# A change to a kernel

A Trainium2 kernel in Tile for eight cores. Each change is traced through the code before it is run; then its result is given, and at the end why.

## The inputs

From the reference program:

~~~python
D_MODEL = 1024
BATCH = 1
SEQ = 1024
DEPTH = 1
HEAD_DIM = 64
MIX_WIDTH = D_MODEL
ATTN_WIDTH = MIX_WIDTH // 2
FOURIER_WIDTH = MIX_WIDTH - ATTN_WIDTH
N_FOURIER_GROUPS = FOURIER_WIDTH // HEAD_DIM
N_Q_HEADS = ATTN_WIDTH // HEAD_DIM
Q_PER_KV = 4
N_KV_HEADS = N_Q_HEADS // Q_PER_KV
KV_WIDTH = N_KV_HEADS * HEAD_DIM
IN_PROJ_WIDTH = FOURIER_WIDTH + ATTN_WIDTH + 2 * KV_WIDTH
WINDOW = 128
BLOCK = 128
N_BUCKETS = 32
MAX_DISTANCE = 128
N_EXPERTS = 16
CAPACITY_FACTOR = 2
D_EXPERT = 1024
N_ADA = 6
EPS = 1e-6
kernel_name = "hybrid_fourier_window_gqa_ec_moe_block"
_drawn_inputs = setup_float32
def setup_float32(seed: int = 0) -> dict:
    key = jax.random.key(0)
    ks = jax.random.split(key, 18)
    f32 = jnp.float32
    nrm = lambda k, shape, s: jax.random.normal(k, shape, f32) * s
    L, D = DEPTH, D_MODEL
    return {
        "x": nrm(ks[0], (BATCH, SEQ, D), 1.0),
        "c": nrm(ks[1], (BATCH, D), 1.0),
        "rel_bias": nrm(ks[2], (N_BUCKETS, N_Q_HEADS), 0.5),
        "w_ada": nrm(ks[3], (L, D, N_ADA * D), 0.5 * D ** -0.5),
        "b_ada": nrm(ks[4], (L, N_ADA * D), 0.02),
        "norm_mix_g": 1.0 + nrm(ks[5], (L, D), 0.02),
        "norm_ffn_g": 1.0 + nrm(ks[6], (L, D), 0.02),
        "w_in": nrm(ks[7], (L, D, IN_PROJ_WIDTH), D ** -0.5),
        "w_fourier": nrm(ks[8], (L, N_FOURIER_GROUPS, HEAD_DIM, HEAD_DIM), HEAD_DIM ** -0.5),
        "b_fourier": nrm(ks[9], (L, N_FOURIER_GROUPS, HEAD_DIM), 0.02),
        "q_norm_g": 1.0 + nrm(ks[10], (L, HEAD_DIM), 0.02),
        "k_norm_g": 1.0 + nrm(ks[11], (L, HEAD_DIM), 0.02),
        "sink": nrm(ks[12], (L, N_Q_HEADS), 1.0),
        "w_out": nrm(ks[13], (L, MIX_WIDTH, D), MIX_WIDTH ** -0.5),
        "w_router": nrm(ks[14], (L, D, N_EXPERTS), D ** -0.5),
        "w_gate": nrm(ks[15], (L, N_EXPERTS, D, D_EXPERT), D ** -0.5),
        "w_up": nrm(ks[16], (L, N_EXPERTS, D, D_EXPERT), D ** -0.5),
        "w_down": nrm(ks[17], (L, N_EXPERTS, D_EXPERT, D), D_EXPERT ** -0.5),
    }
def setup_float32(seed=0):
    import zlib
    import numpy as np
    out = dict(_drawn_inputs(seed))
    spreads = {}
    factors = {'rel_bias': 4.848,
     'b_ada': 3.583,
     'norm_mix_g': 8.0,
     'norm_ffn_g': 8.0,
     'b_fourier': 8.0,
     'q_norm_g': 8.0,
     'k_norm_g': 8.0,
     'sink': 8.0}
    for name, (base, spread) in spreads.items():
        noise = np.random.default_rng([zlib.crc32(name.encode()), seed]).standard_normal(out[name].shape)
        drawn = base * np.exp(spread * noise) if base else spread * noise
        out[name] = __import__('jax').numpy.asarray(drawn.astype(out[name].dtype))
    for name, factor in factors.items():
        out[name] = (out[name] * factor).astype(out[name].dtype)
    return out
def setup_inputs():
    return {k: jnp.asarray(v).astype(jnp.bfloat16) for k, v in setup_float32(0).items()}
~~~

## The kernel

This version passes the check below. Parts that the changes do not touch are left out, as marked.

~~~python
import numpy as np
from concourse import bass, mybir
from concourse.libnrt import PhysicalAddress, get_dma_mask_from_physical, logical_to_physical_core_id
A = mybir.AluOpType
AF = mybir.ActivationFunctionType
AX = mybir.AxisListType
BF = mybir.dt.bfloat16
F16 = mybir.dt.float16
F32 = mybir.dt.float32
ALL8 = ("core_a", "core_b", "hbm")
NEG = -1e30
EPS = 1e-6
SYNC = mybir.DependencyInfo(mybir.DependencyClass.Sync, mybir.DependencyReason.DATA)
I32 = mybir.dt.int32
U32 = mybir.dt.uint32
LANES = 8
GROUP = [list(range(8))]
def input_shard_spec():
    return {
        "w_gate": (None, ALL8, None, None),
        "w_up": (None, ALL8, None, None),
        "w_down": (None, ALL8, None, None),
    }
# ... lines 24 to 34 left out
    dc = np.zeros((128, 256), np.float16)
    for h in range(2):
        s = slice(64 * h, 64 * h + 64)
        dc[s, s] = np.cos(a6) / 8
# ... lines 39 to 52 left out
def kernel(tc, ins, outs):
# ... lines 54 to 60 left out
    scr = nc.dram_tensor("bias_rows", [8, 512], BF)
    xn_d = [nc.dram_tensor(f"xn_rows{h}", [1024, 512], F16) for h in range(2)]
    parts = [nc.dram_tensor(f"part_rows{c}", [1024, 256], BF) for c in range(4)]
    V, S, G, T, Y = nc.vector, nc.scalar, nc.gpsimd, nc.tensor, nc.sync
    def after(later, earlier):
        tc.add_manual_dep(later.ins, earlier.ins.name, SYNC, reason="keep the DMA engines free for an exchange")
        return later
    order = tc.manual_schedule(engines={mybir.EngineType.PE, mybir.EngineType.SP, mybir.EngineType.DVE, mybir.EngineType.Activation, mybir.EngineType.Pool})
    with tc.sbuf_pool(name="keep", bufs=1) as keep, tc.psum_pool(name="ps", bufs=4) as pp, \
            tc.psum_pool(name="pt", bufs=2) as ptt, tc.psum_pool(name="ph", bufs=2) as phh, order:
        def bank(dt=F32):
            return pp.tile([128, 512 if dt == F32 else 1024], dt, name="ps")
        def tbank(dt=F32):
            return ptt.tile([128, 512 if dt == F32 else 1024], dt, name="pt")
        def hbank(dt=F32):
            return phh.tile([128, 512 if dt == F32 else 1024], dt, name="ph")
        wg = [keep.tile([128, 8, 1024], BF, name=f"wg{e}") for e in range(2)]
        wu = [keep.tile([128, 8, 1024], BF, name="wu0"), None]
        xn_v = [t[:, :].rearrange("(r p) c -> p r c", p=128) for t in xn_d]
        x1 = keep.tile([128, 1024], F32, name="x1")
        g2b = keep.tile([128, 1024], F32, name="g2b")
        aff_r = keep.tile([128, 8, 3], F32, name="aff_r")
        modA_all = keep.tile([128, 8, 2], F32, name="modA_all")
        modB_all = keep.tile([128, 8, 4], F32, name="modB_all")
        u_all = keep.tile([128, 8, 512], F16, name="u_all")
        G2 = keep.tile([128, 8], F32, name="G2")
        mod16 = keep.tile([128, 32], F16, name="mod16")
        id16 = keep.tile([128, 128], F16, name="id16")
        idbf = keep.tile([128, 128], BF, name="idbf")
        id32 = keep.tile([128, 128], F32, name="id32")
        flip = keep.tile([128, 128], BF, name="flip")
        iota = keep.tile([128, 128], F16, name="iota")
        pidx = keep.tile([128, 1], F32, name="pidx")
        eps = keep.tile([128, 1], F32, name="eps")
        ones16 = keep.tile([128, 8], F16, name="ones16")
        half16 = keep.tile([128, 1], F16, name="half16")
        meta = keep.tile([128, 8, 2, 3], F16, name="meta")
        code = keep.tile([128, 8, 2], I32, name="code")
        modA = modA_all[:].rearrange("p r j -> p (r j)")
        modB = modB_all[:].rearrange("p r j -> p (r j)")
        def diag_like(t, pattern_step, base, op, cm):
            V.memset(t[:], 1.0)
            G.affine_select(out=t[:], in_=t[:], compare_op=op, fill=0.0, base=base,
                            pattern=[[pattern_step, 128]], channel_multiplier=cm)
        one_cm = tc.sbuf_pool(name="one", bufs=1)
        rot_cm = tc.sbuf_pool(name="rot", bufs=3)
        with tc.collective(replica_groups=GROUP, shared_outs=[modA_all[:], modB_all[:], u_all[:], aff_r[:]] + [t[:, :] for t in xn_d], sems=6) as cc, \
                one_cm as one, rot_cm as rot:
            w_in = ins["w_in"][0].rearrange("(k p) e -> p k e", p=128)
            win = one.tile([128, 8, 1280], BF, name="win")
            Y.dma_start(out=win[:, 0:2, 512:1024], in_=w_in[:, 0:2, 512:1024])
            c8 = one.tile([128, 8], BF, name="c8")
            S.dma_start(out=c8[:], in_=ins["c"][0].rearrange("(p k) -> p k", p=128))
            gmix = one.tile([32, 128], BF, name="gmix")
# ... lines 115 to 118 left out
            wadaA = one.tile([128, 8, 256], BF, name="wadaA")
            Y.dma_start(out=wadaA[:], in_=w_ada[:, :, bass.ds(pid * 256, 256)])
            badaA = one.tile([1, 256], BF, name="badaA")
            Y.dma_start(out=badaA[:], in_=ins["b_ada"][:, bass.ds(pid * 256, 256)])
            xt = one.tile([128, 3, 1024], BF, name="xt")
# ... lines 124 to 126 left out
            rb = one.tile([33, 8], BF, name="rb")
            V.memset(rb[32:33], NEG)
            S.dma_start(out=rb[0:32], in_=ins["rel_bias"][:, :])
            oh = one.tile([33, 512], F16, name="oh")
            S.dma_start(out=oh[:], in_=oh_d[:, :])
            small = one.tile([32, 128], BF, name="small")
            V.memset(small[:], 0.0)
            brow = one.tile([8, 512], BF, name="brow")
            diag_like(id16, -1, 0, A.is_equal, 1)
            diag_like(idbf, -1, 0, A.is_equal, 1)
            diag_like(flip, 1, -127, A.is_equal, 1)
            diag_like(id32, -1, 0, A.is_equal, 1)
            G.iota(iota[:], pattern=[[1, 128]], base=0, channel_multiplier=0, allow_small_or_imprecise_dtypes=True)
            G.iota(pidx[:], pattern=[[0, 1]], base=0, channel_multiplier=1, allow_small_or_imprecise_dtypes=True)
            V.memset(ones16[:], 1.0)
            V.memset(half16[:], 0.5)
            G.iota(code[:], pattern=[[-256, 8], [0, 2]], base=2046, channel_multiplier=-2)
            V.memset(eps[:], EPS)
            G.iota(meta[:, :, :, 0], pattern=[[128, 8], [0, 2]], base=0, channel_multiplier=1, allow_small_or_imprecise_dtypes=True)
            G.dma_start(out=small[8:16], in_=ins["norm_ffn_g"][0].rearrange("(k p) -> k p", p=128))
            G.dma_start(out=small[16:20], in_=ins["b_fourier"][0].rearrange("(k g) d -> k (g d)", g=2))
            for row, name in ((20, "q_norm_g"), (21, "k_norm_g")):
                G.dma_start(out=small[row:row + 1].rearrange("o (h c) -> o h c", h=2), in_=ins[name][:, :].unsqueeze(1).to_broadcast([1, 2, 64]))
            wf = one.tile([128, 4, 128], BF, name="wf")
            V.memset(wf[:], 0.0)
            def keep_warm(where, n=512):
                T.matmul(where[:, 0:n], lhsT=idbf[:], rhs=idbf[:].unsqueeze(1).to_broadcast([128, 4, 128])[:, 0:n // 128], start=True, stop=True)
            def rsqrt(dst, src, scale):
                S.activation(out=dst, in_=src, func=AF.Ln, scale=scale, bias=eps[:])
                S.activation(out=dst, in_=dst, func=AF.Exp, scale=-0.5)
            wps0 = tbank()
            for _ in range(6):
                keep_warm(wps0)
            ce = one.tile([128, 8], F32, name="ce")
            V.tensor_scalar(out=ce[:], in0=c8[:], scalar1=-1.0, scalar2=80.0, op0=A.mult, op1=A.min)
            S.activation(out=ce[:], in_=ce[:], func=AF.Exp)
            V.tensor_scalar_add(ce[:], ce[:], 1.0)
            V.reciprocal(ce[:], ce[:])
            ca = one.tile([128, 8], F16, name="ca")
            V.tensor_tensor(out=ca[:], in0=ce[:], in1=c8[:], op=A.mult)
            bps = tbank()
            T.matmul(bps[0:8, :], lhsT=rb[:], rhs=oh[:], start=True, stop=True)
            S.copy(brow[:], bps[0:8, :])
            Y.dma_start(out=scr[:, :], in_=brow[:])
            def modulate(w, b, n, me):
                mps = hbank()
                for k in range(8):
                    for j in range(n):
                        T.matmul(mps[:, j:j + 1], lhsT=w[:, k, j * 128:j * 128 + 128], rhs=ca[:, k:k + 1],
                                 start=(k == 0 and j == 0), stop=False, skip_group_check=True)
                for j in range(n):
                    T.matmul(mps[:, j:j + 1], lhsT=b[:, j * 128:j * 128 + 128], rhs=ones16[0:1, 0:1], start=False, stop=True, skip_group_check=True)
                return V.tensor_copy(me[:], mps[:, 0:n])
            modA_me = one.tile([128, 2], F32, name="modA_me")
            gate1 = modulate(wadaA, badaA, 2, modA_me)
            inc = cc.remote_dma_broadcast_einops(modA_all[:], modA_me[:], remote_sem=cc.sems[0], repeat="R p j -> S p R j")
            cc.wait_inc(cc.sems[0], inc, acquire=[modA_all[:]])
            for _ in range(3):
                keep_warm(wps0)
            xss = one.tile([128, 3], F32, name="xss")
            xrs = one.tile([128, 3], F32, name="xrs")
            dg = one.tile([128, 3, 128], F16, name="dg")
            hT = one.tile([128, 8, 384], F16, name="hT")
            G1 = one.tile([128, 8], F32, name="G1")
            def norm(t):
                junk = rot.tile([128, 1024], BF, name="junk")
                if t < 2:
                    S.activation(out=junk[:], in_=xt[:, t], func=AF.Square, accum_out=xss[:, t:t + 1])
                else:
                    V.scalar_tensor_tensor(out=junk[:], in0=xt[:, t], scalar=1.0, in1=xt[:, t], op0=A.mult, op1=A.mult, accum_out=xss[:, t:t + 1])
            def factor(t):
                rsqrt(xrs[:, t:t + 1], xss[:, t:t + 1], 1.0 / 1024)
            def diag(t):
                V.tensor_scalar(out=dg[:, t], in0=id16[:], scalar1=xrs[:, t:t + 1], scalar2=None, op0=A.mult)
            def turn_x(t):
                tb = [bank(), bank()]
                for d in range(8):
                    T.matmul(tb[d % 2][:, d // 2 * 128:d // 2 * 128 + 128], lhsT=xt[:, t, d * 128:(d + 1) * 128], rhs=dg[:, t], start=True, stop=True)
                return tb
            def shape(t, tb):
                for d in range(8):
                    src, dst = tb[d % 2][:, d // 2 * 128:d // 2 * 128 + 128], hT[:, d, t * 128:(t + 1) * 128]
                    if d % 2:
                        S.activation(out=dst, in_=src, func=AF.Identity, scale=G1[:, d:d + 1], bias=modA[:, d:d + 1])
                    else:
                        V.tensor_scalar(out=dst, in0=src, scalar1=G1[:, d:d + 1], scalar2=modA[:, d:d + 1], op0=A.mult, op1=A.add)
# ... lines 213 to 222 left out
            vecg = one.tile([128, 8], F32, name="vecg")
# ... lines 224 to 234 left out
            bias = one.tile([128, 8, 386], BF, name="bias")
            Y.dma_start(out=bias[:, :, 0:384], in_=bass.AP(scr[:, :].tensor, 0, [[1, 128], [512, 8], [1, 384]]))
            sink = one.tile([128, 8], BF, name="sink")
            Y.dma_start(out=sink[:], in_=ins["sink"][0].partition_broadcast(128))
            edge = one.tile([128, 2], F32, name="edge")
            Y.dma_start(out=edge[:], in_=edge_d[bass.ds(pid, 1), :].to_broadcast([128, 2]))
            cs = one.tile([128, 8, 256], F16, name="cs")
            Y.dma_start(out=cs[:].rearrange("p k c -> p (k c)"), in_=cs_d[bass.ds(pid, 1), :, :].rearrange("o p c -> (o p) c"))
            dc = one.tile([128, 256], F16, name="dc")
# ... lines 244 to 248 left out
            vec = one.tile([128, 32], F32, name="vec")
            qk_g = one.tile([128, 1], F32, name="qk_g")
            v_sb = one.tile([128, 3, 128], F16, name="v_sb")
            kT = one.tile([128, 386], F16, name="kT")
            kss = one.tile([128, 14], F32, name="kss")
            kn = one.tile([128, 3, 128], F16, name="kn")
            sqk = one.tile([128, 3, 128], F32, name="sqk")
            sqq = one.tile([128, 512], F32, name="sqq")
            u_me = one.tile([128, 512], F16, name="u_me")
            qpair = one.tile([128, 4, 2, 64], F16, name="qpair")
            qT = one.tile([128, 4, 128], F16, name="qT")
# ... lines 260 to 279 left out
            S.square(sqk[:, 2:3], ksrc[1][:, 0:1, 0:128])
            V.tensor_reduce(out=kss[:, 0:6], in_=sqk[:].rearrange("p t (h c) -> p (t h) c", c=64), op=A.add, axis=AX.X)
            rsqrt(kss[:, 0:6], kss[:, 0:6], 1.0 / 64)
            qtp = tbank(F16)
            for i in range(4):
                T.transpose(qtp[:, i * 128:(i + 1) * 128], qpair[:, i].rearrange("p k c -> p (k c)"), id16[:])
            V.tensor_scalar(out=qT[:], in0=qtp[:, 0:512].rearrange("p (i q) -> p i q", i=4), scalar1=qk_g[:], scalar2=None, op0=A.mult)
            for b, n in ((0, 2), (1, 1)):
                V.tensor_tensor(out=kn[:, 2 * b:2 * b + n].rearrange("p t (h c) -> p t h c", h=2), in0=ksrc[b][:, 0:n, 0:128].rearrange("p t (h c) -> p t h c", h=2),
                                in1=kss[:, 4 * b:4 * b + 2 * n].rearrange("p (t h) -> p t h", t=n).unsqueeze(3).to_broadcast([128, n, 2, 64]), op=A.mult)
            V.tensor_scalar(out=bias[:, :, 0:128], in0=bias[:, :, 0:128], scalar1=edge[:, 0:1], scalar2=None, op0=A.add)
            V.tensor_scalar(out=bias[:, :, 256:384], in0=bias[:, :, 256:384], scalar1=edge[:, 1:2], scalar2=None, op0=A.add)
            V.tensor_copy(bias[:, :, 384:386], sink[:].unsqueeze(2).to_broadcast([128, 8, 2]))
            V.memset(kT[:, 384:386], 0.0)
            ups = hbank()
            ktp = tbank(F16)
            for d in range(8):
                if d == 7:
                    for t in range(3):
                        T.transpose(ktp[:, t * 128:(t + 1) * 128], kn[:, t], id16[:])
                T.matmul(ups[:], lhsT=hT[:, d, 128:256], rhs=win[:, d, 0:512], start=(d == 0), stop=(d == 7))
            S.copy(kT[:, 0:384], ktp[:, 0:384])
            gate2 = S.copy(u_me[:], ups[:])
            for b, n in ((0, 2), (1, 1)):
                S.copy(v_sb[:, 2 * b:2 * b + n], ksrc[b][:, 0:n, 128:256])
            inc = cc.remote_dma_broadcast_einops(u_all[:], u_me[:], remote_sem=cc.sems[1], repeat="R p c -> S p R c")
            cc.wait_inc(cc.sems[1], inc, acquire=[u_all[:]])
            wr = one.tile([128, 8, 16], BF, name="wr")
            after(Y.dma_start(out=wr[:], in_=ins["w_router"][0].rearrange("(k p) e -> p k e", p=128)), gate2)
            badaB = one.tile([1, 512], BF, name="badaB")
            Y.dma_start(out=badaB[:], in_=ins["b_ada"][:, bass.ds(pid * 512 + 2048, 512)])
            wadaB = one.tile([128, 8, 512], BF, name="wadaB")
            Y.dma_start(out=wadaB[:], in_=w_ada[:, :, bass.ds(pid * 512 + 2048, 512)])
            wout = one.tile([128, 8, 1024], BF, name="wout")
            w_out = ins["w_out"][0].rearrange("(k p) e -> p k e", p=128)
            for q in range(2):
                Y.dma_start(out=wout[:, 2 * q:2 * q + 2], in_=w_out[:, 2 * q:2 * q + 2])
            ab = one.tile([128, 4, 256], F16, name="ab")
            for ct in range(0, 4, 2):
                fps = tbank()
                for c in range(2):
                    T.matmul(fps[:, c * 256:c * 256 + 128], lhsT=dc[:, 0:128], rhs=wf[:, ct + c], start=True, stop=True)
                    T.matmul(fps[:, c * 256 + 128:c * 256 + 256], lhsT=dc[:, 128:256], rhs=wf[:, ct + c], start=True, stop=True)
                S.copy(ab[:, ct:ct + 2].rearrange("p a b -> p (a b)"), fps[:])
            nm = one.tile([128, 8], F32, name="nm")
            den = one.tile([128, 8], F32, name="den")
            yps = hbank()
            prs, lpss = {}, {}
            yT = one.tile([128, 8, 128], F16, name="yT")
            cu = one.tile([128, 4, 256], F16, name="cu")
            def spread(h):
                lpss[h] = bank()
                T.matmul(lpss[h][:, 0:386], lhsT=flip[:], rhs=bias[:, h], start=True, stop=False)
            def logits(h):
                kv, i = h // 4, h % 4
                lo = slice(64 * kv, 64 * kv + 64)
                lps = lpss.pop(h)
                T.matmul(lps[:, 0:386], lhsT=qT[lo, i], rhs=kT[lo, :], start=False, stop=True)
                V.tensor_reduce(out=nm[:, h:h + 1], in_=lps[:, 0:385], op=A.max, axis=AX.X, negate=True)
                prs[h] = rot.tile([128, 386], F16, name="pr", bufs=5)
                S.activation(out=prs[h][:, 0:385], in_=lps[:, 0:385], func=AF.Exp, bias=nm[:, h:h + 1], accum_out=den[:, h:h + 1])
            def weigh(h):
                kv = h // 4
                lo = slice(64 * kv, 64 * kv + 64)
                ptp = tbank(F16)
                for t in range(3):
                    T.transpose(ptp[:, t * 128:(t + 1) * 128], prs[h][:, t * 128:(t + 1) * 128], id16[:])
                pT = rot.tile([128, 384], F16, name="pT", bufs=4)
                if h % 2:
                    S.copy(pT[:], ptp[:, 0:384])
                else:
                    V.tensor_copy(pT[:], ptp[:, 0:384])
                return pT, lo
            def mix(h, pT, lo):
                for t in range(3):
                    T.matmul(yps[:, h * 64:(h + 1) * 64], lhsT=pT[:, t * 128:(t + 1) * 128], rhs=v_sb[:, t, lo], start=(t == 0), stop=(t == 2))
            dbanks = {}
            def fourier(ct):
                if ct % 2 == 0:
                    dbanks[ct // 2] = hbank()
                dps = dbanks[ct // 2][:, (ct % 2) * 256:(ct % 2) * 256 + 256]
                for r in range(8):
                    T.matmul(dps, lhsT=u_all[:, r, ct * 128:(ct + 1) * 128], rhs=cs[:, r], start=(r == 0), stop=(r == 7))
                if ct % 2:
                    S.copy(cu[:, ct - 1:ct + 1], dbanks[ct // 2][:].rearrange("p (a b) -> p a b", a=2))
            g1b = one.tile([128, 1024], F32, name="g1b")
            rbase = one.tile([128, 16], F32, name="rbase")
            wrs = one.tile([128, 8, 16], F16, name="wrs")
            def across(dst, base, half, where, copy):
                for i in range(4):
                    col = base + half * 4 + i
                    T.matmul(where[:, i * 128:(i + 1) * 128], lhsT=mod16[:, col:col + 1].to_broadcast([128, 128]), rhs=id16[:], start=True, stop=True)
                copy(dst[:, half * 512:(half + 1) * 512], where[:])
            held = {}
            modB_me = one.tile([128, 4], F32, name="modB_me")
            for h in range(2):
                spread(h)
            for h in range(13):
                if h < 8:
                    logits(h)
                if h + 2 < 8:
                    spread(h + 2)
                if 0 <= h - 3 < 8:
                    held[h - 3] = weigh(h - 3)
                if 0 <= h - 5 < 8:
                    mix(h - 5, *held[h - 5])
                if h in (5, 6, 7, 8):
                    fourier(h - 5)
            gateB = modulate(wadaB, badaB, 4, modB_me)
            inc = cc.remote_dma_broadcast_einops(modB_all[:], modB_me[:], remote_sem=cc.sems[5], repeat="R p j -> S p R j")
            cc.wait_inc(cc.sems[5], inc, acquire=[modB_all[:]])
            for q in range(2, 4):
                after(Y.dma_start(out=wout[:, 2 * q:2 * q + 2], in_=w_out[:, 2 * q:2 * q + 2]), gateB)
            gsrc = ins["w_gate"][0, 0].rearrange("(k p) f -> p k f", p=128)
            for q in range(4):
                Y.dma_start(out=wg[0][:, 2 * q:2 * q + 2], in_=gsrc[:, 2 * q:2 * q + 2])
            usrc = ins["w_up"][0, 0].rearrange("(k p) f -> p k f", p=128)
            for q in range(2):
                Y.dma_start(out=wu[0][:, 2 * q:2 * q + 2], in_=usrc[:, 2 * q:2 * q + 2])
            V.reciprocal(den[:], den[:])
            ya = one.tile([128, 512], F16, name="ya")
            V.tensor_tensor(out=ya[:].rearrange("p (h c) -> p h c", h=8), in0=yps[:].rearrange("p (h c) -> p h c", h=8),
                            in1=den[:].unsqueeze(2).to_broadcast([128, 8, 64]), op=A.mult)
            fps = tbank()
            for ct in range(4):
                yfp = fps[:, ct * 128:(ct + 1) * 128]
                T.matmul(yfp, lhsT=ab[:, ct, 0:128], rhs=cu[:, ct, 0:128], start=True, stop=False)
                T.matmul(yfp, lhsT=ab[:, ct, 128:256], rhs=cu[:, ct, 128:256], start=False, stop=True)
            ytp = tbank(F16)
            for i in range(4):
                T.transpose(ytp[:, i * 128:(i + 1) * 128], ya[:, i * 128:(i + 1) * 128], id16[:])
            S.copy(yT[:, 4:8], ytp[:, 0:512].rearrange("p (i q) -> p i q", i=4))
            V.tensor_tensor(out=yT[:, 0:4], in0=fps[:].rearrange("p (a b) -> p a b", a=4), in1=vec[:, 16:20].unsqueeze(2).to_broadcast([128, 4, 128]), op=A.add)
            xss2 = one.tile([128, 4], F32, name="xss2")
            x1h = one.tile([128, 1024], F16, name="x1h")
            xtp = tbank(F16)
            xn2T = one.tile([128, 1024], F16, name="xn2T")
            rps = hbank()
            def send(c):
                inc = cc.remote_dma_broadcast_einops(xn_v[c], x1h[:, c * 512:(c + 1) * 512], remote_sem=cc.sems[3 + c], repeat="R p c -> S p R c")
                cc.wait_inc(cc.sems[3 + c], inc, acquire=[xn_v[c]])
            def turn(c):
                for d in (2 * c, 2 * c + 1):
                    T.transpose(xtp[:, d * 128:(d + 1) * 128], x1h[:, d * 128:(d + 1) * 128], id16[:])
                if c % 2:
                    sl = slice((c - 1) * 256, (c + 1) * 256)
                    V.tensor_copy(xn2T[:, sl], xtp[:, sl])
            opss = [bank() for _ in range(4)]
            for c in range(4):
                for ct in range(4):
                    T.matmul(opss[c][:, 0:256], lhsT=yT[:, ct], rhs=wout[:, ct, c * 256:c * 256 + 256], start=(ct == 0), stop=False)
            V.scalar_tensor_tensor(out=G2[:], in0=modB[:, 16:24], scalar=1.0, in1=vec[:, 8:16], op0=A.add, op1=A.mult)
            V.tensor_copy(mod16[:], modB)
            V.tensor_tensor(out=wrs[:], in0=wr[:], in1=G2[:].unsqueeze(2).to_broadcast([128, 8, 16]), op=A.mult)
            for half in range(2):
                across(g1b, 0, half, hbank(), S.copy)
            bps2 = tbank()
            for d in range(8):
                T.matmul(bps2[:, 0:16], lhsT=mod16[:, 8 + d:9 + d].to_broadcast([128, 128]), rhs=wr[:, d], start=(d == 0), stop=(d == 7))
            V.tensor_copy(rbase[:], bps2[:, 0:16])
            for c in range(4):
                sl = slice(c * 256, c * 256 + 256)
                ops = opss[c]
                for ct in (4, 5, 6, 7):
                    T.matmul(ops[:, 0:256], lhsT=yT[:, ct], rhs=wout[:, ct, sl], start=False, stop=(ct == 7))
                V.tensor_tensor(out=x1[:, sl], in0=ops[:, 0:256], in1=g1b[:, sl], op=A.mult)
                V.tensor_tensor(out=x1[:, sl], in0=x1[:, sl], in1=xt[:, 1, sl], op=A.add)
                S.activation(out=x1h[:, sl], in_=x1[:, sl], func=AF.Copy, scale=xrs[:, 1:2])
                junk = rot.tile([128, 1024], BF, name="junk")
                S.activation(out=junk[:, 0:256], in_=x1h[:, sl], func=AF.Square, accum_out=xss2[:, c:c + 1])
                if c == 1:
                    send(0)
                if c:
                    turn(c - 1)
            turn(3)
            for d in range(8):
                T.matmul(rps[:, 0:16], lhsT=xn2T[:, d * 128:(d + 1) * 128], rhs=wrs[:, d], start=(d == 0), stop=(d == 7))
            g2ps = [bank(), bank()]
            ss2 = one.tile([128, 1], F32, name="ss2")
            eps2 = one.tile([128, 1], F32, name="eps2")
            V.scalar_tensor_tensor(out=eps2[:], in0=xrs[:, 1:2], scalar=EPS, in1=xrs[:, 1:2], op0=A.mult, op1=A.mult)
            V.tensor_reduce(out=ss2[:], in_=xss2[:], op=A.add, axis=AX.X)
            S.activation(out=ss2[:], in_=ss2[:], func=AF.Ln, scale=1.0 / 1024, bias=eps2[:])
            S.activation(out=ss2[:], in_=ss2[:], func=AF.Exp, scale=-0.5)
            rmx = one.tile([128, 1], F32, name="rmx")
            rsum = one.tile([128, 1], F32, name="rsum")
            lg = one.tile([128, 16], F32, name="lg")
            aff = one.tile([128, 16], F32, name="aff")
            pay = one.tile([128, 8, 3], F32, name="pay")
            V.tensor_copy(pay[:, :, 2], ss2[:].to_broadcast([128, 8]))
            V.scalar_tensor_tensor(out=lg[:], in0=rps[:, 0:16], scalar=ss2[:], in1=rbase[:], op0=A.mult, op1=A.add)
            V.tensor_reduce(out=rmx[:], in_=lg[:], op=A.max, axis=AX.X)
            V.tensor_scalar(out=rmx[:], in0=rmx[:], scalar1=-1.0, scalar2=None, op0=A.mult)
            S.activation(out=aff[:], in_=lg[:], func=AF.Exp, bias=rmx[:], accum_out=rsum[:])
            for half in range(2):
                across(g2b, 24, half, g2ps[half], S.copy)
            wps1 = tbank()
            for _ in range(6):
                keep_warm(wps1)
            V.reciprocal(rsum[:], rsum[:])
            V.tensor_scalar(out=pay[:, :, 0:2], in0=aff[:].rearrange("p (s e) -> p s e", s=8), scalar1=rsum[:], scalar2=2.0 ** -27, op0=A.mult, op1=A.max)
            inc = cc.remote_dma_broadcast_einops(aff_r[:], pay[:], remote_sem=cc.sems[2], rearrange="R p S e -> S p R e")
            cc.wait_inc(cc.sems[2], inc, acquire=[aff_r[:]])
            send(1)
        with tc.sbuf_pool(name="two", bufs=1, reuse_waits="tile") as two, tc.sbuf_pool(name="rot2", bufs=3, reuse_waits="tile") as rot2:
            masks = [two.tile([128, 1024], F16, name=f"mask{i}") for i in range(8)]
            key = two.tile([128, 8, 2], F32, name="key")
            key1 = two.tile([128, 8, 2], F32, name="key1")
# ... lines 488 to 492 left out
            arow = [two.tile([128, 1024], F32, name=f"arow{e}") for e in range(2)]
            aps = []
            for e in range(2):
                for half in range(2):
                    aps.append(bank())
                    for i in range(4):
                        R = half * 4 + i
                        T.transpose(aps[-1][:, i * 128:(i + 1) * 128], key1[:, R, e:e + 1].to_broadcast([128, 128]), id32[:])
            def fill(e):
                V.tensor_copy(arow[e][:, 0:512], aps[2 * e][:])
                S.copy(arow[e][:, 512:1024], aps[2 * e + 1][:])
            wd = [two.tile([128, 8, 1024], BF, name=f"wd{e}") for e in range(2)]
            wu[1] = two.tile([128, 8, 1024], BF, name="wu1")
            def load(w, name, e, qs, gate):
                src = ins[name][0, e].rearrange("(k p) f -> p k f", p=128)
                for q in qs:
                    after(Y.dma_start(out=w[e][:, 2 * q:2 * q + 2], in_=src[:, 2 * q:2 * q + 2]), gate)
            zero = two.tile([128, 2048], BF, name="zero")
            G.memset(zero[:], 0.0)
            def clear(cs):
                for c in cs:
                    Y.dma_start(out=parts[c][:, :].rearrange("(p k) c -> p (k c)", p=128), in_=zero[:])
            load(wu, "w_up", 0, (2, 3), gate3)
            load(wd, "w_down", 0, (0, 1), gate3)
            widths = (256, 256, 256, 256)
            cols = [slice(sum(widths[:c]), sum(widths[:c + 1])) for c in range(4)]
            split = (["V", "S", "V", "S", "V", "V", "S", "V"], ["S", "V", "S", "V", "S", "V", "S", "V"])
            rank = two.tile([128, 2, 8], F32, name="rank")
            pick = two.tile([128, 2, 8, 128], F16, name="pick")
            xT = two.tile([128, 2, 8, 128], F16, name="xT")
            wsl = two.tile([128, 2], F32, name="wsl")
            rkps = [hbank(), hbank()]
            gates = {}
            def compare(e):
                for R in range(8):
                    w, m = split[e][R], masks[R]
                    if w == "S":
                        S.activation(out=m[:], in_=arow[e][:], func=AF.Sign, scale=-1.0, bias=key[:, R, e:e + 1])
                    else:
                        gates[e, R] = V.tensor_scalar(out=m[:], in0=arow[e][:], scalar1=key[:, R, e:e + 1], scalar2=None, op0=A.is_lt)
            def count(e, warm=None):
                for n, R in enumerate((range(8), (0, 2, 1, 4, 3, 6, 5, 7))[e]):
                    weight = half16[:] if split[e][R] == "S" else ones16[:, 0:1]
                    for J in range(8):
                        T.matmul(rkps[e][:, J:J + 1], lhsT=masks[R][:, J * 128:(J + 1) * 128], rhs=weight,
                                 start=(n == 0 and J == 0), stop=(n == 7), skip_group_check=True)
                    for _ in range(((1, 1, 1, 1, 0, 0, 0, 0), (1, 1, 1, 0, 1, 0, 0, 0))[e][n]):
                        keep_warm(warm)
            idx = two.tile([128, 2], I32, name="idx")
            dgs = two.tile([128, 2, 128], F16, name="dgs")
            xg = [[two.tile([128, 512], F16, name=f"xg{e}_{h}") for h in range(2)] for e in range(2)]
            def choose(e):
                V.tensor_scalar(out=rank[:, e], in0=rkps[e][:, 0:8], scalar1=64.0 * split[e].count("S"), scalar2=None, op0=A.add)
                mp = tbank()
                warm = tbank()
                for J in range(8):
                    V.tensor_scalar(out=pick[:, e, J], in0=iota[:], scalar1=rank[:, e, J:J + 1], scalar2=None, op0=A.is_equal)
                    T.matmul(mp[:, 0:3], lhsT=pick[:, e, J], rhs=meta[:, J, e], start=(J == 0), stop=(J == 7))
                    if e == 0 and J < 7:
                        keep_warm(warm, 128)
                gates[e] = V.tensor_copy(idx[:, e:e + 1], mp[:, 0:1])
                V.tensor_scalar(out=dgs[:, e], in0=id16[:], scalar1=mp[:, 1:2], scalar2=None, op0=A.mult)
                V.tensor_scalar(out=wsl[:, e:e + 1], in0=mp[:, 2:3], scalar1=2.0 ** -15, scalar2=None, op0=A.mult)
            def rows(e):
                return bass.IndirectOffsetOnAxis(ap=idx[:, e:e + 1].bitcast(U32), axis=0)
            def gather(e):
                for h in range(2):
                    G.indirect_dma_start(xg[e][h][:], None, xn_d[h][:, :], rows(e))
            def settle(e):
                gb = [bank(), bank()]
                for d in range(8):
                    T.matmul(gb[d % 2][:, d // 2 * 128:d // 2 * 128 + 128], lhsT=xg[e][d // 4][:, d % 4 * 128:(d % 4 + 1) * 128], rhs=dgs[:, e], start=True, stop=True)
                for d in range(8):
                    src = gb[d % 2][:, d // 2 * 128:d // 2 * 128 + 128]
                    if d % 2:
                        S.activation(out=xT[:, e, d], in_=src, func=AF.Identity, scale=G2[:, d:d + 1], bias=modB[:, 8 + d:9 + d])
                    else:
                        V.tensor_scalar(out=xT[:, e, d], in0=src, scalar1=G2[:, d:d + 1], scalar2=modB[:, 8 + d:9 + d], op0=A.mult, op1=A.add)
            act = [two.tile([128, 8, 128], BF, name=f"act{e}") for e in range(2)]
            def project(w, e, half):
                ps = bank()
                for d in range(8):
                    for i in range(4):
                        f = half * 4 + i
                        T.matmul(ps[:, i * 128:(i + 1) * 128], lhsT=w[e][:, d, f * 128:(f + 1) * 128], rhs=xT[:, e, d],
                                 start=(d == 0 and i == 0), stop=(d == 7), skip_group_check=True)
                return ps
            def gate(e, half):
                gp = project(wg, e, half)
                sg = rot2.tile([128, 512], F32, name="sg")
                gates["silu"] = S.activation(out=sg[:], in_=gp[:], func=AF.Silu)
                return sg
            def up(e, half, sg):
                ps = project(wu, e, half)
                V.tensor_tensor(out=act[e][:, half * 4:half * 4 + 4].rearrange("p a b -> p (a b)"), in0=sg[:], in1=ps[:], op=A.mult)
# ... lines 588 to 613 left out
            recv_t = keep.tile([128, 8192], BF, name="wg0")
            out_all = [keep.tile([128, 8, 256], BF, name=f"out_all{c}") for c in range(n_c)]
# ... lines 616 to 618 left out
            with tc.collective(replica_groups=GROUP, shared_outs=recvs + [t[:] for t in out_all], sems=2 * n_c + 2) as cc:
                y0 = two.tile([128, 4, 256], BF, name="y0")
# ... lines 621 to 638 left out
                y1 = two.tile([128, 4, 256], BF, name="y1")
                def down(cs):
                    yps = {c: hbank() for c in cs}
                    for c, fs in (((0, range(4)), (1, range(2)), (0, range(4, 8)), (1, range(2, 8))) if len(cs) == 2 else ((cs[0], range(8)),)):
                        for f in fs:
                            T.matmul(yps[c][:, 0:256], lhsT=act[1][:, f], rhs=wd[1][:, f, cols[c]], start=(f == 0), stop=(f == 7))
                    for c in cs:
                        V.scalar_tensor_tensor(out=y1[:, c], in0=yps[c][:, 0:256], scalar=wsl[:, 1:2], in1=g2b[:, cols[c]], op0=A.mult, op1=A.mult)
                        G.indirect_dma_start(parts[c][:, :], rows(1), y1[:, c], None, compute_op=A.add)
                def exchange(c):
                    inc = cc.remote_dma_broadcast_einops(recvs[c], parts[c][:, :].rearrange("(s p) c -> p s c", p=128), remote_sem=cc.sems[c],
                                                          local_sem=cc.sems[2 * n_c + 1], rearrange="R p S c -> S p R c")
                    cc.wait_inc(cc.sems[c], inc, acquire=[recvs[c]])
                def sent(c):
                    cc.wait_inc(cc.sems[2 * n_c + 1], nc.gpsimd.remote_dma_broadcast_local_sem_inc, acquire_for_writing=[parts[c][:, :]], block_collective=(c == n_c - 1))
                def total(c):
                    sl, w = cols[c], widths[c]
                    fps = hbank()
                    for R in range(8):
                        T.matmul(fps[:, 0:w], lhsT=idbf[:], rhs=recvs[c][:, R], start=(R == 0), stop=(R == 7))
                    V.tensor_tensor(out=out_all[c][:, 0], in0=fps[:, 0:w], in1=x1[:, sl], op=A.add)
                def deliver(c):
                    sl = cols[c]
                    for arm in tc.SwitchCoreId([mybir.EngineType.Pool], n=256):
                        r = arm.logical % 8
                        if r == 0:
                            cc.wait_inc(cc.sems[n_c + c], 7 * LANES, acquire=[out_all[c][:]])
                        else:
                            home = logical_to_physical_core_id(arm.logical - r, arm.node_id_4, trn_type="TRN2")
# ... lines 668 to 671 left out
                            cc.remote_dma(out_all[c][:, r], out_all[c][:, 0], remote_sem=cc.sems[n_c + c], pid=to.pnc, routing_id=to.rid,
                                          dma_engine_mask=sum(1 << k for k in lanes), local_sem=cc.sems[2 * n_c])
                            cc.wait_inc(cc.sems[2 * n_c], LANES, acquire_for_writing=[out_all[c][:, 0]], block_collective=(c == n_c - 1))
                    with tc.If(pid == 0):
                        Y.dma_start(out=out[0].rearrange("(r p) c -> p r c", p=128)[:, :, sl], in_=out_all[c][:])
# ... lines 677 to 696 left out
~~~

## The check

Each version is built for the chip and then run in the instruction-level simulator with its race detector on. The run must end, and the outputs must be finite and agree with the reference within bounds. A version can fail by a data race, a semaphore race, a deadlock, NaN or inf, wrong values, a read of memory that it has not written, or a refusal by the build. The simulator fills memory that was never written with NaN and refuses most reads of bytes that still belong to an earlier tile. Tile gives a tile its slot at its first write; tiles of one tag take their slots in the order in which the code first writes them, while other ready work may be reordered; a deadlock over slots is found when the kernel is built.

## Change 1, to the kernel above

~~~diff
--- before.py
+++ after.py
@@ -144,7 +144,10 @@
             V.memset(eps[:], EPS)
             G.iota(meta[:, :, :, 0], pattern=[[128, 8], [0, 2]], base=0, channel_multiplier=1, allow_small_or_imprecise_dtypes=True)
             G.dma_start(out=small[8:16], in_=ins["norm_ffn_g"][0].rearrange("(k p) -> k p", p=128))
-            G.dma_start(out=small[16:20], in_=ins["b_fourier"][0].rearrange("(k g) d -> k (g d)", g=2))
+            bfr = one.tile([1, 512], BF, name="bfr")
+            G.dma_start(out=bfr[:].rearrange("o (g d) -> o g d", g=8), in_=ins["b_fourier"][:, :, :])
+            onesr = one.tile([1, 128], F16, name="onesr")
+            V.memset(onesr[:], 1.0)
             for row, name in ((20, "q_norm_g"), (21, "k_norm_g")):
                 G.dma_start(out=small[row:row + 1].rearrange("o (h c) -> o h c", h=2), in_=ins[name][:, :].unsqueeze(1).to_broadcast([1, 2, 64]))
             wf = one.tile([128, 4, 128], BF, name="wf")
@@ -168,8 +171,7 @@
             T.matmul(bps[0:8, :], lhsT=rb[:], rhs=oh[:], start=True, stop=True)
             S.copy(brow[:], bps[0:8, :])
             Y.dma_start(out=scr[:, :], in_=brow[:])
-            def modulate(w, b, n, me):
-                mps = hbank()
+            def modulate(w, b, n, me, mps):
                 for k in range(8):
                     for j in range(n):
                         T.matmul(mps[:, j:j + 1], lhsT=w[:, k, j * 128:j * 128 + 128], rhs=ca[:, k:k + 1],
@@ -178,7 +180,7 @@
                     T.matmul(mps[:, j:j + 1], lhsT=b[:, j * 128:j * 128 + 128], rhs=ones16[0:1, 0:1], start=False, stop=True, skip_group_check=True)
                 return V.tensor_copy(me[:], mps[:, 0:n])
             modA_me = one.tile([128, 2], F32, name="modA_me")
-            gate1 = modulate(wadaA, badaA, 2, modA_me)
+            gate1 = modulate(wadaA, badaA, 2, modA_me, hbank())
             inc = cc.remote_dma_broadcast_einops(modA_all[:], modA_me[:], remote_sem=cc.sems[0], repeat="R p j -> S p R j")
             cc.wait_inc(cc.sems[0], inc, acquire=[modA_all[:]])
             for _ in range(3):
@@ -291,12 +293,18 @@
             V.tensor_scalar(out=bias[:, :, 256:384], in0=bias[:, :, 256:384], scalar1=edge[:, 1:2], scalar2=None, op0=A.add)
             V.tensor_copy(bias[:, :, 384:386], sink[:].unsqueeze(2).to_broadcast([128, 8, 2]))
             V.memset(kT[:, 384:386], 0.0)
+            lpss = {}
+            def spread(h):
+                lpss[h] = bank()
+                T.matmul(lpss[h][:, 0:386], lhsT=flip[:], rhs=bias[:, h], start=True, stop=False)
             ups = hbank()
             ktp = tbank(F16)
             for d in range(8):
                 if d == 7:
                     for t in range(3):
                         T.transpose(ktp[:, t * 128:(t + 1) * 128], kn[:, t], id16[:])
+                    for h in range(2):
+                        spread(h)
                 T.matmul(ups[:], lhsT=hT[:, d, 128:256], rhs=win[:, d, 0:512], start=(d == 0), stop=(d == 7))
             S.copy(kT[:, 0:384], ktp[:, 0:384])
             gate2 = S.copy(u_me[:], ups[:])
@@ -312,24 +320,14 @@
             Y.dma_start(out=wadaB[:], in_=w_ada[:, :, bass.ds(pid * 512 + 2048, 512)])
             wout = one.tile([128, 8, 1024], BF, name="wout")
             w_out = ins["w_out"][0].rearrange("(k p) e -> p k e", p=128)
-            for q in range(2):
+            for q in range(4):
                 Y.dma_start(out=wout[:, 2 * q:2 * q + 2], in_=w_out[:, 2 * q:2 * q + 2])
-            ab = one.tile([128, 4, 256], F16, name="ab")
-            for ct in range(0, 4, 2):
-                fps = tbank()
-                for c in range(2):
-                    T.matmul(fps[:, c * 256:c * 256 + 128], lhsT=dc[:, 0:128], rhs=wf[:, ct + c], start=True, stop=True)
-                    T.matmul(fps[:, c * 256 + 128:c * 256 + 256], lhsT=dc[:, 128:256], rhs=wf[:, ct + c], start=True, stop=True)
-                S.copy(ab[:, ct:ct + 2].rearrange("p a b -> p (a b)"), fps[:])
             nm = one.tile([128, 8], F32, name="nm")
             den = one.tile([128, 8], F32, name="den")
             yps = hbank()
-            prs, lpss = {}, {}
+            prs = {}
             yT = one.tile([128, 8, 128], F16, name="yT")
             cu = one.tile([128, 4, 256], F16, name="cu")
-            def spread(h):
-                lpss[h] = bank()
-                T.matmul(lpss[h][:, 0:386], lhsT=flip[:], rhs=bias[:, h], start=True, stop=False)
             def logits(h):
                 kv, i = h // 4, h % 4
                 lo = slice(64 * kv, 64 * kv + 64)
@@ -370,13 +368,28 @@
                     col = base + half * 4 + i
                     T.matmul(where[:, i * 128:(i + 1) * 128], lhsT=mod16[:, col:col + 1].to_broadcast([128, 128]), rhs=id16[:], start=True, stop=True)
                 copy(dst[:, half * 512:(half + 1) * 512], where[:])
+            ab = one.tile([128, 4, 256], F16, name="ab")
+            def fold():
+                for ct in range(0, 4, 2):
+                    fps = tbank()
+                    for c in range(2):
+                        T.matmul(fps[:, c * 256:c * 256 + 128], lhsT=dc[:, 0:128], rhs=wf[:, ct + c], start=True, stop=True)
+                        T.matmul(fps[:, c * 256 + 128:c * 256 + 256], lhsT=dc[:, 128:256], rhs=wf[:, ct + c], start=True, stop=True)
+                    S.copy(ab[:, ct:ct + 2].rearrange("p a b -> p (a b)"), fps[:])
             held = {}
             modB_me = one.tile([128, 4], F32, name="modB_me")
-            for h in range(2):
-                spread(h)
             for h in range(13):
                 if h < 8:
                     logits(h)
+                if h == 2:
+                    fold()
+                if h == 8:
+                    gateB = modulate(wadaB, badaB, 4, modB_me, tbank())
+                    inc = cc.remote_dma_broadcast_einops(modB_all[:], modB_me[:], remote_sem=cc.sems[5], repeat="R p j -> S p R j")
+                    cc.wait_inc(cc.sems[5], inc, acquire=[modB_all[:]])
+                    gsrc = ins["w_gate"][0, 0].rearrange("(k p) f -> p k f", p=128)
+                    for q in range(4):
+                        after(Y.dma_start(out=wg[0][:, 2 * q:2 * q + 2], in_=gsrc[:, 2 * q:2 * q + 2]), gateB)
                 if h + 2 < 8:
                     spread(h + 2)
                 if 0 <= h - 3 < 8:
@@ -385,17 +398,6 @@
                     mix(h - 5, *held[h - 5])
                 if h in (5, 6, 7, 8):
                     fourier(h - 5)
-            gateB = modulate(wadaB, badaB, 4, modB_me)
-            inc = cc.remote_dma_broadcast_einops(modB_all[:], modB_me[:], remote_sem=cc.sems[5], repeat="R p j -> S p R j")
-            cc.wait_inc(cc.sems[5], inc, acquire=[modB_all[:]])
-            for q in range(2, 4):
-                after(Y.dma_start(out=wout[:, 2 * q:2 * q + 2], in_=w_out[:, 2 * q:2 * q + 2]), gateB)
-            gsrc = ins["w_gate"][0, 0].rearrange("(k p) f -> p k f", p=128)
-            for q in range(4):
-                Y.dma_start(out=wg[0][:, 2 * q:2 * q + 2], in_=gsrc[:, 2 * q:2 * q + 2])
-            usrc = ins["w_up"][0, 0].rearrange("(k p) f -> p k f", p=128)
-            for q in range(2):
-                Y.dma_start(out=wu[0][:, 2 * q:2 * q + 2], in_=usrc[:, 2 * q:2 * q + 2])
             V.reciprocal(den[:], den[:])
             ya = one.tile([128, 512], F16, name="ya")
             V.tensor_tensor(out=ya[:].rearrange("p (h c) -> p h c", h=8), in0=yps[:].rearrange("p (h c) -> p h c", h=8),
@@ -403,14 +405,13 @@
             fps = tbank()
             for ct in range(4):
                 yfp = fps[:, ct * 128:(ct + 1) * 128]
-                T.matmul(yfp, lhsT=ab[:, ct, 0:128], rhs=cu[:, ct, 0:128], start=True, stop=False)
+                T.matmul(yfp, lhsT=bfr[:, ct * 128:(ct + 1) * 128], rhs=onesr[:], start=True, stop=False)
+                T.matmul(yfp, lhsT=ab[:, ct, 0:128], rhs=cu[:, ct, 0:128], start=False, stop=False)
                 T.matmul(yfp, lhsT=ab[:, ct, 128:256], rhs=cu[:, ct, 128:256], start=False, stop=True)
-            ytp = tbank(F16)
-            for i in range(4):
-                T.transpose(ytp[:, i * 128:(i + 1) * 128], ya[:, i * 128:(i + 1) * 128], id16[:])
-            S.copy(yT[:, 4:8], ytp[:, 0:512].rearrange("p (i q) -> p i q", i=4))
-            V.tensor_tensor(out=yT[:, 0:4], in0=fps[:].rearrange("p (a b) -> p a b", a=4), in1=vec[:, 16:20].unsqueeze(2).to_broadcast([128, 4, 128]), op=A.add)
+            S.copy(yT[:, 0:4], fps[:].rearrange("p (a b) -> p a b", a=4))
             xss2 = one.tile([128, 4], F32, name="xss2")
+            xrs2 = one.tile([128, 1], F32, name="xrs2")
+            V.tensor_tensor(out=xrs2[:], in0=xrs[:, 1:2], in1=xrs[:, 1:2], op=A.mult)
             x1h = one.tile([128, 1024], F16, name="x1h")
             xtp = tbank(F16)
             xn2T = one.tile([128, 1024], F16, name="xn2T")
@@ -425,9 +426,17 @@
                     sl = slice((c - 1) * 256, (c + 1) * 256)
                     V.tensor_copy(xn2T[:, sl], xtp[:, sl])
             opss = [bank() for _ in range(4)]
+            def project_out(cts, c):
+                for ct in cts:
+                    T.matmul(opss[c][:, 0:256], lhsT=yT[:, ct], rhs=wout[:, ct, c * 256:c * 256 + 256], start=(ct == 0), stop=(ct == 7))
             for c in range(4):
-                for ct in range(4):
-                    T.matmul(opss[c][:, 0:256], lhsT=yT[:, ct], rhs=wout[:, ct, c * 256:c * 256 + 256], start=(ct == 0), stop=False)
+                project_out((0, 1), c)
+            ytp = tbank(F16)
+            for i in range(4):
+                T.transpose(ytp[:, i * 128:(i + 1) * 128], ya[:, i * 128:(i + 1) * 128], id16[:])
+            S.copy(yT[:, 4:8], ytp[:, 0:512].rearrange("p (i q) -> p i q", i=4))
+            for c in range(4):
+                project_out((2, 3), c)
             V.scalar_tensor_tensor(out=G2[:], in0=modB[:, 16:24], scalar=1.0, in1=vec[:, 8:16], op0=A.add, op1=A.mult)
             V.tensor_copy(mod16[:], modB)
             V.tensor_tensor(out=wrs[:], in0=wr[:], in1=G2[:].unsqueeze(2).to_broadcast([128, 8, 16]), op=A.mult)
@@ -440,13 +449,18 @@
             for c in range(4):
                 sl = slice(c * 256, c * 256 + 256)
                 ops = opss[c]
-                for ct in (4, 5, 6, 7):
-                    T.matmul(ops[:, 0:256], lhsT=yT[:, ct], rhs=wout[:, ct, sl], start=False, stop=(ct == 7))
+                project_out((4, 5, 6, 7), c)
                 V.tensor_tensor(out=x1[:, sl], in0=ops[:, 0:256], in1=g1b[:, sl], op=A.mult)
                 V.tensor_tensor(out=x1[:, sl], in0=x1[:, sl], in1=xt[:, 1, sl], op=A.add)
-                S.activation(out=x1h[:, sl], in_=x1[:, sl], func=AF.Copy, scale=xrs[:, 1:2])
+                gate4 = S.activation(out=x1h[:, sl], in_=x1[:, sl], func=AF.Copy, scale=xrs[:, 1:2])
                 junk = rot.tile([128, 1024], BF, name="junk")
-                S.activation(out=junk[:, 0:256], in_=x1h[:, sl], func=AF.Square, accum_out=xss2[:, c:c + 1])
+                if c < 3:
+                    S.activation(out=junk[:, 0:256], in_=x1h[:, sl], func=AF.Square, accum_out=xss2[:, c:c + 1])
+                else:
+                    V.scalar_tensor_tensor(out=junk[:, 0:256], in0=x1[:, sl], scalar=xrs2[:], in1=x1[:, sl], op0=A.mult, op1=A.mult, accum_out=xss2[:, c:c + 1])
+                if c == 1:
+                    usrc = ins["w_up"][0, 0].rearrange("(k p) f -> p k f", p=128)
+                    after(Y.dma_start(out=wu[0][:, 0:2], in_=usrc[:, 0:2]), gate4)
                 if c == 1:
                     send(0)
                 if c:
@@ -457,7 +471,7 @@
             g2ps = [bank(), bank()]
             ss2 = one.tile([128, 1], F32, name="ss2")
             eps2 = one.tile([128, 1], F32, name="eps2")
-            V.scalar_tensor_tensor(out=eps2[:], in0=xrs[:, 1:2], scalar=EPS, in1=xrs[:, 1:2], op0=A.mult, op1=A.mult)
+            V.tensor_scalar(out=eps2[:], in0=xrs2[:], scalar1=EPS, scalar2=None, op0=A.mult)
             V.tensor_reduce(out=ss2[:], in_=xss2[:], op=A.add, axis=AX.X)
             S.activation(out=ss2[:], in_=ss2[:], func=AF.Ln, scale=1.0 / 1024, bias=eps2[:])
             S.activation(out=ss2[:], in_=ss2[:], func=AF.Exp, scale=-0.5)
@@ -468,8 +482,7 @@
             pay = one.tile([128, 8, 3], F32, name="pay")
             V.tensor_copy(pay[:, :, 2], ss2[:].to_broadcast([128, 8]))
             V.scalar_tensor_tensor(out=lg[:], in0=rps[:, 0:16], scalar=ss2[:], in1=rbase[:], op0=A.mult, op1=A.add)
-            V.tensor_reduce(out=rmx[:], in_=lg[:], op=A.max, axis=AX.X)
-            V.tensor_scalar(out=rmx[:], in0=rmx[:], scalar1=-1.0, scalar2=None, op0=A.mult)
+            V.tensor_reduce(out=rmx[:], in_=lg[:], op=A.max, axis=AX.X, negate=True)
             S.activation(out=aff[:], in_=lg[:], func=AF.Exp, bias=rmx[:], accum_out=rsum[:])
             for half in range(2):
                 across(g2b, 24, half, g2ps[half], S.copy)
@@ -512,7 +525,7 @@
             def clear(cs):
                 for c in cs:
                     Y.dma_start(out=parts[c][:, :].rearrange("(p k) c -> p (k c)", p=128), in_=zero[:])
-            load(wu, "w_up", 0, (2, 3), gate3)
+            load(wu, "w_up", 0, (1, 2, 3), gate3)
             load(wd, "w_down", 0, (0, 1), gate3)
             widths = (256, 256, 256, 256)
             cols = [slice(sum(widths[:c]), sum(widths[:c + 1])) for c in range(4)]
~~~

### Trace

1. Hunks in order.
 - New tiles `bfr` [1,512] BF and `onesr` [1,128] F16; the DMA into `small[16:20]` goes.
 - `modulate` takes its PSUM tile as an argument; the first call passes `hbank()`.
 - `spread`/`lpss` move up; `spread(0)`, `spread(1)` are issued on PE inside the `ups` loop at d=7 (tag ps).
 - `wout` loads all four quarters at once; the `ab` block becomes `fold()`, called at h=2 (tag pt).
 - modB's modulate, broadcast and wait (`sems[5]`) move to h=8, with a pt tile instead of ph; the `wg[0]` loads get `after(..., gateB)`.
 - Fourier bias enters as a K=1 matmul; `yT[:, 0:4]` becomes an ACT copy; the `ya` transposes move between `project_out` pieces.
 - `xrs2`; column 3 of `xss2` comes from DVE; `wu[0]` quarter 0 loads after `gate4`; `eps2` from `xrs2`; `rmx` uses `negate=True`; `load(wu, ...)` covers (1, 2, 3).

2. Bias row. The old layout was `"(k g) d -> k (g d)", g=2`, so column k of `vec[:, 16:20]` held groups 2k and 2k+1, 128 values. The new flat row has element g*64+d; the slice ct*128 to ct*128+127 is groups 2ct and 2ct+1. For ct=3 that is 384 to 511, inside 512. The DMA shapes are [1,8,64] on both sides, same dtype. `onesr` is set by a DVE memset before use. The matmul has lhsT [1,128], rhs [1,128] and output [128,128], giving bias[p] in every column, as the broadcast did. BF stationary with F16 moving already occurs in `rhs=ones16[0:1, 0:1]` against the BF `b`.

3. What still reads `small[16:20]`? `V.memset(small[:], 0.0)` writes all 32 rows, so any transpose of it sees zeros, and the only printed read of `vec[:, 16:20]` is removed. No NaN arises here.

4. Flags in `fps`. For ct=0: start, add, add-and-stop; ct=1 then starts at columns 128 to 255. The Trainium skill's PSUM page says `first_mm` clears bits over the whole bank, not data. Each group of three finishes before the next starts, so a cleared bit of a finished group costs nothing. Values hold.

5. `project_out`. Group c lives alone in bank c of four ps slots. Pieces (0,1), (2,3), (4..7) run with start only at ct=0 and stop only at ct=7. Between them PE writes `ytp`, the `across` tiles and `bps2`, all other tiles, hence other banks. No foreign `first_mm` reaches these sums. `yT[:, 0:4]` is written before the (0,1) piece and `yT[:, 4:8]` before the (4..7) piece.

6. Does moving the `ya` transposes create a cycle? PE order: `fps`, project (0,1) for four banks, `ytp`, project (2,3). ACT order: copy of `fps`, copy of `ytp`. DVE makes `ya` from `yps`, complete after `mix(7)` at h=12. Each wait points to something earlier in its engine's order.

7. Tag pt, two slots. First writes now run: `ktp`, fold's two tiles, `weigh(0)` to `weigh(4)`, mps at h=8, `weigh(5)` to `weigh(7)`, `fps`, `ytp`, `bps2`, `xtp`, `wps1`. `xtp` is named before `ytp` but first written in `turn(0)`, at c=1, after `bps2`. At h=2 PE issues logits(2), then fold; `weigh(0)` at h=3 needs the first fold tile freed by `S.copy(ab...)`, which is ahead of any copy of `weigh(0)` on ACT. At h=8 mps needs the tile of `weigh(3)`, freed by its ACT copy queued at h=6. `weigh(5)` needs that of `weigh(4)`, freed by DVE at h=7; `weigh(6)` then needs mps, freed by `V.tensor_copy(me...)`. At the end `bps2` needs `fps` freed by its ACT copy, `xtp` needs `ytp` freed likewise, and `wps1` needs `bps2` freed by the `rbase` copy. Every release precedes.

8. Tag ph, two slots. The sequence loses the modB tile: `ups`, `yps` (h=5), `dbanks[0]` (h=5), `dbanks[1]` (h=7), two `across` tiles, `rps`. `dbanks[0]` takes the slot of `ups`, or that of whichever ph tile is already released; `dbanks[1]` follows the `cu` copy of h=6. `across` follows the `cu` copy of h=8 and the read of `yps` into `ya`. One fewer contender makes it easier.

9. Tag ps at the moved `spread`. PE now needs two ps slots before the last `ups` matmul. `ksrc[0]` and `ksrc[1]` are still live: their last reads are the `v_sb` copies, on ACT after `S.copy(u_me[:], ups[:])`, which needs the d=7 matmul behind the spreads. Could `spread(1)` wait for a `ksrc` slot? That would be a cycle. The allocation of `ksrc` and of the q tile is in the left-out lines 260 to 279. With `ksrc` as two ps tiles, 2 + 2 = 4 fill the tag exactly. The q result must be consumed before `qtp`, since `qpair` is transposed there, and the `turn_x` banks are consumed into `hT` before the projections that read those parts of it. So at most two ps tiles with pending later reads are seen in the printed lines, and two slots remain. Had `spread(1)` been left to wait for a `ksrc` slot there would be a deadlock, but the printed lines do not show it. A residual risk stays here.

10. Inputs of the moved spreads. `bias` columns 0:128, 256:384 and 384:386 are finished on DVE above the loop; `flip` comes from set-up. PE waits on those DVE operations, which wait on `kss`, `ksrc` and Y loads issued earlier, none of them behind the d=7 matmul. Then `spread(4)` at h=2 needs bank 0 freed by exp(0) on ACT, issued at h=0, ahead of the fold copies. The open spread groups sit in banks apart from `ups`.

11. modB at h=8. Pool order of the collective stays `sems[0]`, `[1]`, `[5]`, `[3]`, `[2]`, `[4]`; only the position in the source moves. `fourier(3)` follows at h=8 but needs `u_all`, whose wait precedes. On SP the order is `wr`, `badaB`, `wadaB`, four `wout` loads, then `wg` behind `gateB`. `gateB` needs `wadaB`, ahead of the waiting entry. No SP load is behind `gateB` that PE needs before it. `modB` readers (`G2`, `mod16` and, later, `settle`) come after the acquire.

12. Weights. `wu[0]` quarter 0 loads [:, 0:2] after `gate4`, defined in the same trip c=1; quarters 1, 2, 3 come from `load`. All eight k rows have a writer. `gate4` needs `wout`, loaded ahead on SP. `wout` quarters 0 to 3 each load once.

13. Norm arithmetic. For c=3: sum of (x1 * xrs2) * x1 = sum of (x1*xrs)^2, matching columns 0 to 2 apart from the F16 rounding of `x1h`. Both tensor inputs are in SBUF from partition 0, and `norm(2)` already uses this instruction with `accum_out`. `xrs2` is written before the loop from `xrs[:, 1:2]`, filled by `factor` much earlier. `eps2` = EPS*xrs^2 as before. `negate=True` on a max reduction appears already in `logits`; it replaces the multiply by -1.

14. Space: 1024 + 256 + 4 bytes per partition before padding; growth is small and the sum over left-out tiles cannot be formed.

15. Weighing. Values, flags, slot orders and waits close on printed lines. The riskiest new access is `spread(1)` taking a ps slot ahead of the d=7 matmul; two slots are left beside `ksrc`, as far as the printed lines go. A slot deadlock there is the main alternative, ahead of any value fault. The forecast is that the version passes.

Verdict before the run: it passes the check (chance of passing: 84 in 100).

### Result

The version passed the check.

## Why change 1 passed

A near version deadlocked:

~~~text
concourse.bass_interp.DeadlockException: Deadlock detected!
Tile ph_566 (needed by I-567, InstMatmult from kernel.py::178) is waiting for a slot of tag 'ph' (without tag= or offset=, a tile's tag is its name) of pool 'ph' (bufs=2); all of that tag's slots are held by ph_436, ph_557.
If the tiles on a line above must be live at the same time, raise bufs= for their tag or give some of them another tag.
Core 0, ins I-568, InstMatmult from kernel.py::178 deadlocked waiting for instruction I-567, InstMatmult from kernel.py::178 to start in instruction I-568
[cut]
~~~

From that version to this one:

~~~diff
--- before.py
+++ after.py
@@ -172,6 +172,5 @@
             S.copy(brow[:], bps[0:8, :])
             Y.dma_start(out=scr[:, :], in_=brow[:])
-            def modulate(w, b, n, me):
-                mps = hbank()
+            def modulate(w, b, n, me, mps):
                 for k in range(8):
                     for j in range(n):
@@ -182,5 +181,5 @@
                 return V.tensor_copy(me[:], mps[:, 0:n])
             modA_me = one.tile([128, 2], F32, name="modA_me")
-            gate1 = modulate(wadaA, badaA, 2, modA_me)
+            gate1 = modulate(wadaA, badaA, 2, modA_me, hbank())
             inc = cc.remote_dma_broadcast_einops(modA_all[:], modA_me[:], remote_sem=cc.sems[0], repeat="R p j -> S p R j")
             cc.wait_inc(cc.sems[0], inc, acquire=[modA_all[:]])
@@ -386,5 +385,5 @@
                     fold()
                 if h == 8:
-                    gateB = modulate(wadaB, badaB, 4, modB_me)
+                    gateB = modulate(wadaB, badaB, 4, modB_me, tbank())
                     inc = cc.remote_dma_broadcast_einops(modB_all[:], modB_me[:], remote_sem=cc.sems[5], repeat="R p j -> S p R j")
                     cc.wait_inc(cc.sems[5], inc, acquire=[modB_all[:]])
~~~

The tightest place is the PSUM bank for the modB projection, which now runs at `h == 8`, before `fourier(3)` in the same trip. Tag ph has two slots. `yps`, first written by `mix(0)` at h=5, stays live until `ya` is formed after the loop. `dbanks[1]`, first written by `fourier(2)` at h=7, is freed only by `S.copy(cu[:, ct - 1:ct + 1], ...)`, which needs `fourier(3)`'s matmuls. PE is under manual order, so those stand behind the projection.

The near version still had `mps = hbank()` inside `modulate`. Its message says the ph tile for I-567 waits while ph_436 and ph_557 hold both slots: by the code these are `yps` and `dbanks[1]`, the two ph tiles written and not yet released at that point, though the message prints no source names for them.

`modulate(wadaB, badaB, 4, modB_me, tbank())` takes a pt slot instead. There the tile of `weigh(3)` is released by an ACT copy queued at h=6, and `V.tensor_copy(me[:], mps[:, 0:n])` releases the new tile for `weigh(6)`. The deciding rule, from the message and the code: a tile must not wait for a slot whose release depends on later work of the same ordered engine.

In the passing kernel `modulate` also used `hbank()`, but after the loop, so `fourier(3)` preceded it.

On a chip. No chip run of this version is shown, and a pass in the simulator leaves that open.

The trace in hindsight. The pass was reached through step 7, whose pt walk at h=8 is right: slots of `weigh(3)` and `weigh(4)`, then `weigh(6)` behind the copy of `mps`. No step's conclusion was found false. Step 7 speaks of a copy of `weigh(0)` on ACT, but head 0 is even, so that copy is `V.tensor_copy` on DVE; the release by `S.copy(ab...)` holds all the same. Step 5's list of what PE writes between the pieces leaves out `xtp`, also a separate pt tile. Step 8 saw that ph "loses the modB tile" but called that merely "easier"; it never asked whether `hbank()` at h=8 would hang, so the bank choice was not recognised as essential. Step 15 named `spread(1)` the riskiest access instead. Step 9 rested on the left-out allocation of `ksrc` and the q tile; the pass settles that no slot deadlock arises there.

To carry over. When a PSUM-using block moves into a software-pipelined loop on an engine with manual order, list the tiles of its tag live at that trip, and check that each slot it needs is released by work ahead of it rather than by a later matmul of the same trip.
